# A change to a kernel

A Trainium2 kernel in raw Bass. Each change is traced through the code before it is run; then its result is given, and at the end why.

## The inputs

From the reference program:

~~~python
D_MODEL = 1024
BATCH = 1
SEQ = 256
DEPTH = 2
GRID_W = 64
CTX_LEN = 256
CHUNK = 64
SHORT_CONV = 3
GLA_HEADS = 4
GLA_DK = 128
GLA_DV = 256
GLA_GATE_RANK = 16
GLA_GATE_TAU = 16.0
SSD_HEADS = 16
SSD_HEADDIM = 64
SSD_STATE = 128
SSD_GROUPS = 2
DT_MIN = 0.001
DT_MAX = 0.1
CONF_CH = D_MODEL
CONF_KERNEL = 31
GDN_HEADS = 8
GDN_DK = 128
GDN_DV = 128
N_EXPERTS = 16
EC_CAPACITY = 2
EXPERT_FF = D_MODEL
GLA_QK = GLA_HEADS * GLA_DK
GLA_V = GLA_HEADS * GLA_DV
SSD_INNER = SSD_HEADS * SSD_HEADDIM
SSD_BC = SSD_GROUPS * SSD_STATE
GDN_QK = GDN_HEADS * GDN_DK
GDN_V = GDN_HEADS * GDN_DV
AB_SPLITS = (GLA_QK, GLA_QK, GLA_V, GLA_V, 2 * GLA_GATE_RANK, SSD_INNER, SSD_INNER, SSD_BC, SSD_BC, 2 * SSD_HEADS)
IN_AB = 2 * GLA_QK + 2 * GLA_V + 2 * GLA_GATE_RANK + 2 * SSD_INNER + 2 * SSD_BC + 2 * SSD_HEADS
AB_MIX = GLA_V + SSD_INNER
CD_SPLITS = (CONF_CH, CONF_CH, GDN_QK, GDN_QK, GDN_V, GDN_V, 2 * GDN_HEADS, 2 * GDN_HEADS)
CD_MIX = CONF_CH + GDN_V
~~~

The reference program's inputs, by name, type and shape:

~~~text
x: float32 [1, 256, 1024]
c: float32 [1, 1024]
ctx: float32 [1, 256, 1024]
c_ctx: float32 [1024]
mod_w: float32 [2, 1024, 6144]
mod_b: float32 [2, 6144]
norm1_g: float32 [2, 1024]
norm2_g: float32 [2, 1024]
ab_w_in: float32 [1, 1024, 5696]
ab_b_in: float32 [1, 5696]
ab_w_out: float32 [1, 2048, 1024]
ab_b_out: float32 [1, 1024]
gla_w_gate2: float32 [1, 2, 16, 512]
gla_b_gate2: float32 [1, 2, 512]
gla_norm_g: float32 [1, 1024]
ssd_conv_w: float32 [1, 3, 1536]
ssd_conv_b: float32 [1, 1536]
ssd_dt_bias: float32 [1, 2, 16]
ssd_a_log: float32 [1, 2, 16]
ssd_d: float32 [1, 16]
ssd_norm_g: float32 [1, 1024]
cd_w_in: float32 [1, 1024, 6176]
cd_b_in: float32 [1, 6176]
cd_w_out: float32 [1, 2048, 1024]
cd_b_out: float32 [1, 1024]
conf_dw_w: float32 [1, 31, 1024]
conf_dw_b: float32 [1, 1024]
conf_ln_g: float32 [1, 1024]
conf_ln_b: float32 [1, 1024]
gdn_conv_w: float32 [1, 3, 3072]
gdn_a_log: float32 [1, 2, 8]
gdn_dt_bias: float32 [1, 2, 8]
gdn_norm_g: float32 [1, 1024]
moe_router: float32 [2, 1024, 16]
moe_w1: float32 [2, 16, 1024, 1024]
moe_w3: float32 [2, 16, 1024, 1024]
moe_w2: float32 [2, 16, 1024, 1024]
final_norm_g: float32 [1024]
~~~

## The kernel

This version passes the check below. Parts that the changes do not touch are left out, as marked.

~~~python
from contextlib import ExitStack
import concourse.bass as bass
from concourse import mybir
ALU = mybir.AluOpType
ACT = mybir.ActivationFunctionType
F32 = mybir.dt.float32
I32 = mybir.dt.int32
BF16 = mybir.dt.bfloat16
AX = mybir.AxisListType
P = 128
D = 1024
KD = D // P
SEQ = 256
T = 2 * SEQ
NT = T // P
# ... lines 16 to 69 left out
def weight_groups():
# ... lines 71 to 74 left out
    scale, half = mod(0, 1), mod(0, 2)
# ... lines 76 to 95 left out
        for n, (stage, i, dmas) in enumerate(self.groups):
# ... lines 97 to 101 left out
def hybrid_backbone(nc, A, out):
    rg = Ring()
    assert tuple(rg.place[rg.first[f"moe{layer}"]] % RING for layer in range(2)) == MOE_SLOT
    with ExitStack() as ctx:
        def sem(name):
            return ctx.enter_context(nc.semaphore(name))
        def sb(name, shape, dt=F32, stack=ctx):
            return stack.enter_context(nc.sbuf_tensor(name, shape, dt))
        bank01 = ctx.enter_context(nc.psum_tensor("bank01", [P, 2, 512], F32))
        bank23 = ctx.enter_context(nc.psum_tensor("bank23", [P, 2, 512], F32))
        ps = [bank01[:, 0, :], bank01[:, 1, :], bank23[:, 0, :], bank23[:, 1, :]] \
# ... lines 113 to 115 left out
        hT = sb("hT", [P, KD, T])
        cols = sb("cols", [P, NCOLS])
        modT = sb("modT", [P, 2, 12, 4, 2])
# ... lines 119 to 126 stand in the diff
        rstd = sb("rstd", [P, T])
        iota1 = sb("iota1", [P, CAP])
# ... lines 129 to 137 left out
        with ExitStack() as st:
# ... lines 139 to 161 left out
            with ExitStack() as s2:
                zmix = sb("zmix", [P, 8, T], F32, s2)
                xs_t = sb("xs_t", [P, 8, NT, P], F32, s2)
                bmc = sb("bmc", [P, 2, T], F32, s2)
                cmc = sb("cmc", [P, 2, T], F32, s2)
# ... lines 167 to 170 left out
                row1 = sb("row1", [P, T], F32, s2)
                sqb = sb("sqb", [P, T], F32, s2)
# ... lines 173 to 179 stand in the diff
                ws = [hT[:, 4, :], hT[:, 5, :]]
                states = [[s_in[:, 0, :], s_in[:, 1, :]], [s_in[:, 2, :], small[:, :]]]
                squared = [sqb[:, :], hT[:, 4, :], hT[:, 5, :], mrow[:, :]]
# ... lines 183 to 257 left out
        consts_in = sem("consts_in")
        consts_made = sem("consts_made")
        S = {}
        def sg(name):
# ... lines 262 to 267 stand in the diff
                eng.drain().then_inc(sg(name), 1)
        def slot(n):
# ... lines 270 to 273 left out
        def load_experts(sp, first, layer):
            last = 12 * Q - 1
            order = [(gi, q) for gi in range(12 * Q) for q in range(4) if (gi, q) not in SPARE[layer] + EARLY]
            def part(gi, c0, n):
                return A["moe_w"][layer, gi, :, c0:c0 + n]
# ... lines 279 to 281 left out
            def free(gi, q):
                g, k = order[order.index((gi, q)) - 4 * RING]
                if k == 3:
                    sp.wait_ge(w_used, first + g + 1)
# ... lines 286 to 292 stand in the diff
                sp.wait_ge(sg("htok_turned"), 2 * NT)
                sp.dma_start(hT[:, :, :].rearrange("p k t -> p (k t)"), part(RING, 0, 4096)).then_inc(spare_in, 16)
            else:
# ... lines 296 to 303 left out
                sp.dma_start(hT[:, :, 0:SEQ], part(RING, 0, 2048).rearrange("p (k t) -> p k t", t=SEQ)).then_inc(spare_in, 16)
# ... lines 305 to 312 left out
                sp.dma_start(hT[:, :, SEQ:T], part(RING, 2048, 2048).rearrange("p (k t) -> p k t", t=SEQ)).then_inc(spare_in, 16)
# ... lines 314 to 322 left out
        def load_group(sp, n, stage, i):
            s, got = rg.place[n] % RING, landed[n % RING]
            if stage.startswith("mod"):
                layer, r = int(stage[3]), int(stage[4])
                sp.dma_start(ring[:, s, :, :].rearrange("p g n -> p (g n)"), A["mod_w"][layer, r, i]).then_inc(got, 16)
            elif stage in ("gla", "ssd", "cd"):
                w = A["cd_w"] if stage == "cd" else A["ab_w"]
                base, count = {"gla": (0, 25), "ssd": (25, 20), "cd": (0, 49)}[stage]
                m = 1 if stage == "gla" and i == 0 else min(8, count - i)
                sp.dma_start(ring[:, s, :, :].rearrange("p a (b n) -> p (a b) n", b=2)[:, 0:m, :],
                             w[base + i:base + i + m].rearrange("c p n -> p c n")).then_inc(got, 16)
# ... lines 334 to 437 left out
        def norm_tokens(cw, g):
            n = cw // 4
            return slice(T - cw + n * g, T - cw + n * g + n)
# ... lines 441 to 444 left out
                eng.wait_ge(sg("h_ready"), (KD + NORM_ACT * (i - 1) if i else 0) + k + 1)
        def out_scaled_at(layer, c):
# ... lines 447 to 452 stand in the diff
            sp.dma_start(x[:, :, :], A["xT"].rearrange("(k p) t -> p k t", p=P)).then_inc(consts_in, 16)
            for n, (stage, i, dmas) in enumerate(rg.groups):
                if stage in ("moe0", "moe1"):
# ... lines 456 to 469 stand in the diff
            def group_in(n):
                pe.wait_ge(landed[n % RING], rg.landed[n])
            def keep_warm(n, bank):
                for _ in range(n):
                    mm(ps[bank][:, 0:P], ident[:, :], ident[:, :], start=True, stop=True, skip_group_check=True)
            def modulation_rows(layer, r, halves=(0, 1)):
# ... lines 476 to 479 left out
                for kh in halves:
# ... lines 481 to 485 left out
                    for k in range(4):
                        for g in range(4):
                            last = mm(ps[6][32 * g:32 * g + 32, :], act_c[:, 4 * kh + k, :], w[:, g, k, :],
                                      start=(kh == 0 and k == 0), stop=(kh == 1 and k == 3),
                                      tile_position=(0, 32 * g))
# ... lines 491 to 495 left out
            def modulation_turn(layer, r):
# ... lines 497 to 499 left out
                if layer or r:
                    pe.wait_ge(sg("mod_added"), 3 * layer + r)
# ... lines 502 to 539 left out
            def gla_gate(n):
                h, d = n // 2, n % 2
                if n == 0:
                    pe.wait_ge(consts_in, 80)
# ... lines 544 to 659 left out
            def gla():
                def turn_and_match(n, d):
# ... lines 662 to 664 left out
                    for t in range(NT):
                        tt = slice(t * P, (t + 1) * P)
                        last = mm(ps[1][:, tt], K0[d][:, tt], QG[n % 3][:, tt], start=True, stop=True, skip_group_check=True)
                    last.then_inc(sg("gla_att"), 1)
                def direction(h, d, more):
# ... lines 670 to 672 left out
                    for c in range(NC):
                        b = 64 * (c % 2)
                        last = mm(gla_kv_at(c), kdt[b:b + 64, c // 2, :],
                                  g_v[b:b + 64, bass.ds(2 * h, 2), c // 2, :], start=True, stop=True, skip_group_check=True,
                                  tile_position=(b, 0))
# ... lines 678 to 687 left out
                    for c in range(NC):
# ... lines 689 to 691 left out
                        last = mm(ps[6 + c // 4][b:b + 64, 256 * (c // 2 % 2):256 * (c // 2 % 2) + 256],
                                  QG[n % 3][:, 64 * c:64 * c + 64], sS[:, c, :], start=False, stop=True, skip_group_check=True,
                                  tile_position=(0, b))
# ... lines 695 to 704 left out
                for h in range(GH):
# ... lines 706 to 710 left out
                    for e in range(2):
                        for t in range(NT):
                            src = (g_q if t < 2 else g_k)[:, h, (t % 2) * 256 + e * P:(t % 2) * 256 + e * P + P]
                            last = nc.tensor.transpose(ps[2 * (h % 2) + e][:, t * P:(t + 1) * P], src, ident[:, :])
                    last.then_inc(sg("head_turned"), 1)
            def ssd_gates():
                pe.wait_ge(sg("turn_copied"), counts_ssd)
                pe.wait_ge(sg("conv_silu"), 12)
# ... lines 719 to 726 stand in the diff
                    nc.tensor.transpose(ps[0][:, t * P:(t + 1) * P], dtc[:, t * P:(t + 1) * P], ident[:, :])
                    nc.tensor.transpose(ps[1][:, t * P:(t + 1) * P], ac[:, t * P:(t + 1) * P], ident[:, :])
# ... lines 729 to 752 stand in the diff
                    if v:
                        pe.wait_ge(sg("ssd_ws"), v)
                    mm(ps[6], bm_t[:, g, ssd_order(d, i), :], wv[v % 2], start=True, stop=True).then_inc(sg("kv"), 1)
                def item_inter(v):
                    g, d, i = SSD_ITEMS[v]
                    pe.wait_ge(sg("ssd_state"), v + 1)
                    mm(ps[6], cmc[:, g, tiles[ssd_order(d, i + 1)]], states[d][i % 2], start=True, stop=True).then_inc(sg("ssd_inter"), 1)
                def item_add(v):
# ... lines 761 to 764 left out
                    for c in range(4):
                        last = mm(ps[c][:, tiles[ssd_order(d, i + 1)]], ws[v % 2][:, c * P:(c + 1) * P], ident[:, :],
                                  start=(v % 6 == 0), stop=True, skip_group_check=True)
                    last.then_inc(sg("ssd_acc"), 1)
                def outputs(k, q):
# ... lines 770 to 773 left out
                    if k == 4 and q == 0:
                        pe.wait_ge(sg("ssd_skip"), 2)
# ... lines 776 to 797 stand in the diff
                        item_add(SSD_ACC[z])
                    outputs(k, q)
                    if z - 1 in SSD_KV:
# ... lines 801 to 806 stand in the diff
                pe.wait_ge(sg("gate_cums"), 2)
                pe.wait_ge(sg("mod_added"), 5)
                for t in range(NT):
                    nc.tensor.transpose(ps[7][:, t * P:(t + 1) * P], gcb[:, t * P:(t + 1) * P], ident[:, :])
                mm(ps[6][:, 0:256], ones[:, :], albuf2, start=True, stop=True).then_inc(sg("gate_cums_turned"), 1)
            def gdn():
                tiles = [slice(t * P, (t + 1) * P) for t in range(NT)]
                half = [slice(0, 64), slice(64, 128)]
# ... lines 815 to 817 left out
                def level_r(p, l):
# ... lines 819 to 825 left out
                    for d in range(2):
                        for t in range(NT):
                            if l < 6:
                                for hf in ((0, 1), (1, 0))[d]:
                                    r = half[hf]
                                    last = mm(U4[r, d ^ hf, t, :], S[r, d, t, r], H[r, d ^ hf, t, :], start=True, stop=True,
                                              skip_group_check=True, tile_position=(64 * hf, 64 * hf))
                            else:
                                to, of = half[d], half[1 - d]
                                last = mm(U4[to, d, t, :], S[of, d, t, to], H[of, 1, t, :], start=True, stop=True,
                                          skip_group_check=True, tile_position=(64 - 64 * d, 64 * d))
                    last.then_inc(sg("gdn_R"), 1)
                def level_p(p, l):
# ... lines 839 to 846 left out
                    for d in range(2):
                        for t in range(NT):
                            if l < 6:
                                for hf in ((0, 1), (1, 0))[d]:
                                    r, v = half[hf], d ^ hf
                                    last = mm(P4[r, v, t, :], H[r, v, t, :], Rs[r, v, t, :], start=True, stop=True,
                                              skip_group_check=True, tile_position=(64 * hf, 64 * hf))
                            else:
                                r = half[d]
                                last = mm(P4[r, d, t, :], H[r, 0, t, :], Rs[r, d, t, :], start=True, stop=True,
                                          skip_group_check=True, tile_position=(64 * d, 64 * d))
# ... lines 858 to 975 left out
                def fill(it, n):
# ... lines 977 to 1062 left out
            def out_projection_ab():
                def product(v, n):
                    bank, half, k0, right, start = {1: (0, 0, 0, [mixA[:, k, 0:SEQ] for k in range(8)], True),
# ... lines 1066 to 1116 left out
            def route(layer, streams):
                tiles = [t for t in range(NT) if t // 2 in streams]
# ... lines 1119 to 1140 left out
                nc.tensor.transpose(ps[3][:, 0:P], lgT, ident[:, :]).then_inc(sg("logits_turned"), 1)
# ... lines 1142 to 1156 left out
            def experts(layer, streams):
                first = rg.first[f"moe{layer}"]
                def gather(q, b):
                    if q >= Q or b >= 2 * len(streams):
                        return
                    half, s = b // len(streams), streams[b % len(streams)]
# ... lines 1163 to 1191 left out
                def product(q, gi, kh, lhs, banks, ks=range(4)):
# ... lines 1193 to 1198 left out
                    for k in ks:
# ... lines 1200 to 1208 left out
                        for s in streams:
                            for j in range(4):
                                last = mm(ps[banks + s][32 * j:32 * j + 32, :], lhs[s][:, 4 * kh + k, 32 * j:32 * j + 32],
                                          piece(g, k, j), start=(kh == 0 and k == 0), stop=(kh == 1 and k == 3),
                                          tile_position=(0, 32 * j))
# ... lines 1214 to 1234 left out
                def turn_gates(u):
                    if u >= 2 * len(streams):
                        return
                    s, half = streams[u // 2], u % 2
# ... lines 1239 to 1338 left out
        def _(act):
# ... lines 1340 to 1348 left out
            def norm(i, layer, which, cw):
                if i == 0:
                    act.wait_ge(consts_in, 48)
                    for k in range(KD // 2):
                        A_(hT[:, k, T - cw:T], x[:, k, T - cw:T], ACT.Square).then_inc(sg("norm_squared"), 1)
# ... lines 1354 to 1362 left out
                for k in range(NORM_ACT if i else KD):
                    act.wait_ge(sg("norm_scaled"), 8 * i + k + 1)
                    for s in range(2):
# ... lines 1366 to 1368 left out
                        last = A_(hT[:, k, cc], hT[:, k, cc], ACT.Identity, bias=mod(layer, 3 * which, k, s),
                                  scale=afac[:, layer, which, k, s:s + 1])
                    last.then_inc(sg("h_ready"), 1)
            def gla_exps(n):
# ... lines 1373 to 1379 left out
                A_(K1[d], K1[d], ACT.Exp, scale=1.0 / 16).then_inc(sg("gla_exps"), 1)
            def gla_logits(n):
                h, d = n // 2, n % 2
                act.wait_ge(sg("gla_gz"), n + 1)
                A_(gz, ps[6 + n % 2][:, :], ACT.Identity, bias=col("gla_bg", 4 * d + h)).then_inc(sg("gla_z"), 1)
            def gla_softplus(n):
# ... lines 1386 to 1390 left out
                A_(gl, gu, ACT.Ln, bias=1.0).then_inc(sg("gla_lnz"), 1)
# ... lines 1392 to 1397 left out
            def finish_conv(p, dest, conv_bias):
# ... lines 1399 to 1401 left out
                A_(to, conv_sum(p)[:, p["c0"]:T], ACT.Silu, bias=conv_bias(p)).then_inc(sg("conv_silu"), 1)
# ... lines 1403 to 1414 left out
            def project_gla(dest):
                p = PLAN["gla"][0]
                act.wait_ge(sg("proj_done"), 1)
                A_(dest(p), ps[0][:, :], ACT.Identity, bias=p["bias"]).then_inc(sg("proj_evacuated"), 1)
# ... lines 1419 to 1450 left out
            def project(made, dest, conv_bias=None, between=None):
                waiting = None
                for j, p in enumerate(made):
                    bank, c0 = ps[p["no"] % 4], p["c0"]
                    act.wait_ge(sg("proj_done"), p["no"] + 1 - 4 * len(PAIRS))
                    if p["how"] == "conv":
# ... lines 1457 to 1462 left out
                        A_(conv_pad(p)[:, s0:2, 1:SEQ + 1], bank[:, c0:T].rearrange("p (s t) -> p s t", t=SEQ), ACT.Identity,
                           bias=p["bias"]).then_inc(sg("proj_evacuated"), 1)
                        act.drain().then_inc(sg("conv_in"), 1)
                    elif p["how"] in ("gate", "glu"):
# ... lines 1467 to 1469 left out
                        A_(gsig[i % 2] if p["how"] == "gate" else gval[i % 2], bank[:, SEQ:T],
                           ACT.Sigmoid if p["how"] == "gate" else ACT.Identity, bias=p["bias"]).then_inc(sg("proj_evacuated"), 1)
                        if p["how"] == "glu":
                            act.drain().then_inc(sg("glu_in"), 1)
                    else:
                        A_(dest(p), bank[:, c0:T], ACT.Silu if p["how"] == "silu" else ACT.Identity,
                           bias=p["bias"]).then_inc(sg("proj_evacuated"), 1)
# ... lines 1477 to 1485 left out
            def gate_softplus(j):
# ... lines 1487 to 1490 left out
                if j == 30:
# ... lines 1492 to 1494 left out
                    A_(ekd, ekd, ACT.Exp).then_inc(sg("gate_exps"), 1)
# ... lines 1496 to 1505 left out
                if j == 6:
                    act.wait_ge(sg("sp_abs"), 2)
                    A_(alogx[0:64, :], cols[0:64, COL_AT["gdn_alog"]:COL_AT["gdn_alog"] + 1], ACT.Exp)
                    A_(g_u[0:64, :], g_u[0:64, :], ACT.Exp, scale=-1.0).then_inc(sg("sp_u"), 1)
# ... lines 1510 to 1512 left out
            def gdn():
# ... lines 1514 to 1534 left out
                def decay(n, d):
# ... lines 1536 to 1543 left out
                    A_(e, e, ACT.Exp, scale=-1.0).then_inc(sg("gdn_E"), 1)
# ... lines 1545 to 1608 left out
                for k in range(KD):
                    act.wait_ge(sg("conf_scaled"), k + 1)
                    A_(conf[:, k, :], conf[:, k, :], ACT.Silu, bias=col("conf_bb", k), scale=col("conf_g", k)).then_inc(sg("conf_done"), 1)
# ... lines 1612 to 1629 left out
            def route(layer, streams):
                n = 2 * len(streams)
                for m in range(2 * n):
# ... lines 1633 to 1635 left out
                    if m == 1:
                        act.wait_ge(sg("logits_shifted"), layer + 1)
                        A_(aff[:, NT - n:NT, :], aff[:, NT - n:NT, :], ACT.Exp).then_inc(sg("aff_exp"), 1)
            def experts(layer, streams):
                def gather(q, b):
                    if q >= Q or b >= 2 * len(streams):
                        return
                    half, s = b // len(streams), streams[b % len(streams)]
# ... lines 1644 to 1681 left out
                for dt in range(KD):
                    act.wait_ge(sg("moe_added"), 8 * (Q * layer + Q - 1) + dt + 1)
                    A_(hT[:, dt, cc], x[:, dt, cc], ACT.Square).then_inc(sg("norm_squared"), 1)
            def ssd_softplus(j):
                if j == 6:
                    act.wait_ge(sg("sp_abs"), 1)
                    A_(alog_e[64:128, :], cols[64:128, COL_AT["ssd_alog"]:COL_AT["ssd_alog"] + 1], ACT.Exp)
                    A_(sp_u[64:128, :], sp_u[64:128, :], ACT.Exp, scale=-1.0).then_inc(sg("sp_u"), 1)
# ... lines 1690 to 1692 left out
            def ssd_gates():
                act.wait_ge(sg("gate_gap"), 1)
                A_(albuf[:, :, :], albuf[:, :, :], ACT.Ln)
                A_(eal[:, :, :], ps[2][:, 0:256].rearrange("p (t r) -> p t r", t=NT), ACT.Exp)
                A_(cdec[:, :, :], acT[:, :, :], ACT.Exp)
# ... lines 1698 to 1714 stand in the diff
                        act.wait_ge(sg("ssd_sums"), c - 3)
                    A_(squared[c % 4], zmix[:, c, :], ACT.Square).then_inc(sg("ssd_squares"), 1)
# ... lines 1717 to 1758 left out
            def dest(p):
# ... lines 1760 to 1765 left out
                return {"q": g_q, "k": g_k, "r": mixA, "z": zmix, "bm": bmc, "cm": cmc}[p["kind"]][:, p["i"], :]
            def ssd_conv_bias(p):
                return col("ssd_cb", {"xs": 0, "bm": 8, "cm": 10}[p["kind"]] + p["i"])
            act.dma_start(dsk[:, :], A["ssd_d"].broadcast_to([P, SH])).then_inc(consts_in, 16)
            act.wait_ge(consts_in, 48)
# ... lines 1771 to 1773 left out
            act.dma_start(w2p[:, :, :], A["w2p"]).then_inc(consts_in, 16)
            act.dma_start(vbias[:, :, :].rearrange("p e c -> p (e c)"), A["gla_bv"].broadcast_to([P, 8 * P])).then_inc(consts_in, 16)
# ... lines 1776 to 1778 left out
            act.dma_start(router[:, :, :], A["router"][0]).then_inc(sg("router_in"), 16)
            act.wait_ge(sg("conv_pads"), 1)
            project_ssd(dest, ssd_conv_bias)
# ... lines 1782 to 1788 stand in the diff
            route(0, (0, 1))
            experts(0, (0, 1))
# ... lines 1791 to 1794 left out
            act.dma_start(router[:, :, :], A["router"][1]).then_inc(sg("router_in"), 16)
# ... lines 1796 to 1803 left out
        def _(dve):
            V = nc.vector
            def modulation(layer, r):
                dve.wait_ge(sg("mod_turned"), 3 * layer + r + 1)
                src = ps[7][:, :].rearrange("p (q g s) -> p g q s", q=4, g=4)[:, :, :, 0:2]
                bias = col(f"mod_b{layer}", 16 * r, 16).rearrange("p (g q) -> p g q", g=4).unsqueeze(3).broadcast_to([P, 4, 4, 2])
                V.tensor_tensor(modT[:, layer, 4 * r:4 * r + 4, :, :], src, bias, ALU.add)
                dve.drain().then_inc(sg("mod_added"), 1)
# ... lines 1812 to 1816 left out
            def squares(cw):
                for k in range(KD // 2, KD):
                    xk = x[:, k, T - cw:T]
                    V.tensor_tensor(hT[:, k, T - cw:T], xk, xk, ALU.mult).then_inc(sg("norm_squares2"), 1)
# ... lines 1821 to 1827 left out
            def norm(i, cw):
# ... lines 1829 to 1832 left out
                for k in range(KD):
                    V.tensor_tensor(hT[:, k, c0:T], x[:, k, c0:T], norm_bank(i)[:, 0:cw], ALU.mult).then_inc(sg("norm_scaled"), 1)
# ... lines 1835 to 1887 left out
            def pair_sum(u, n, dest):
# ... lines 1889 to 1894 left out
                V.scalar_tensor_tensor(to, pair_banks(u)[bank], p["bias"], src, ALU.add, ALU.add).then_inc(sg("pair_out"), 1)
# ... lines 1896 to 1982 left out
            def gate_softplus(j):
# ... lines 1984 to 1986 left out
                if j == 25:
                    dve.wait_ge(sg("gate_cums_turned"), 2)
# ... lines 1989 to 2017 left out
                if j == 20:
# ... lines 2019 to 2025 left out
                    last.then_inc(sg("gate_cums"), 1)
# ... lines 2027 to 2038 left out
            def gdn():
                tiles = [slice(t * P, (t + 1) * P) for t in range(NT)]
                half = [slice(0, 64), slice(64, 128)]
                def order(i, d):
                    return (1, 0, 3, 2)[i] if d else i
                def keys(n):
# ... lines 2045 to 2050 left out
                    V.tensor_tensor(k_t[:, n, :, :], k_t[:, n, :, :],
                                    skT[:, :, 0, n:n + 1].broadcast_to([P, NT, P]), ALU.mult).then_inc(sg("gdn_Kt"), 1)
# ... lines 2053 to 2057 left out
                def level(p, l):
# ... lines 2059 to 2062 left out
                    for mask, to, name in ((hmask, Hb[(l + 1) % 3], "gdn_H"), (fmask, Fb[p % 2], "gdn_F")):
                        V.copy_predicated(to, mask[:, l, :].unsqueeze(1).unsqueeze(1).broadcast_to([P, 2, NT, 64]), P4).then_inc(sg(name), 1)
# ... lines 2065 to 2080 left out
                def near(n, d):
# ... lines 2082 to 2190 left out
                for g in range(4):
                    og2 = q_t[:, 2 * g:2 * g + 2, :, :]
                    V.tensor_tensor(og2, og2, onr[:, 2 * g:2 * g + 2, :].unsqueeze(3).broadcast_to([P, 2, 2, P]), ALU.mult).then_inc(sg("head_normed"), 1)
# ... lines 2194 to 2205 left out
            def out_projection_ab():
                def mix(to, a, b):
                    return V.tensor_tensor(to, a, b, ALU.subtract)
                lat, ctx_ = slice(SEQ, T), slice(0, SEQ)
                dve.drain()
                dve.wait_ge(sg("weights_mixed"), out_mixed(0, 0))
                t1 = [v[:, :, :].rearrange("p a (b t) -> p (a b) t", t=SEQ) for v in (bmc, cmc)]
                t2 = bm_t[:, :, :, :].rearrange("p a (b t) c -> p (a b) (t c)", b=2)
                mix(t2, zmix[:, 0:4, lat], t1[0])
                for j, v in enumerate((s_in[:, 2, :], row1[:, :])):
                    mix(v.rearrange("p (a t) -> p a t", t=SEQ), zmix[:, 4 + 2 * j:6 + 2 * j, lat], t1[1][:, 2 * j:2 * j + 2, :])
                dve.drain().then_inc(sg("pair_out"), 1)
                for k in range(8):
                    mix(mixed_out[4][k], zmix[:, k, ctx_], mixed_out[2][k])
# ... lines 2220 to 2226 stand in the diff
                        y = s_in[:, n // 2, SEQ * (n % 2):SEQ * (n % 2) + SEQ]
                        dve.wait_ge(sg("prod_done"), out_product(v, product))
# ... lines 2229 to 2233 left out
                        last = V.tensor_tensor(hT[:, c, cc], x[:, c, cc], x[:, c, cc], ALU.mult)
# ... lines 2235 to 2237 left out
            def out_projection(layer, streams, bias):
                for s in streams:
                    for h in range(2):
                        last = V.tensor_tensor(gbias[:, 4 * h:4 * h + 4, s], modT[:, layer, 4 + h, :, s], col(bias, 4 * h, 4), ALU.mult)
                last.then_inc(sg("out_bias"), 1)
                for c in range(8):
# ... lines 2244 to 2247 left out
                    V.tensor_tensor(hT[:, c, cc], x[:, c, cc], x[:, c, cc], ALU.mult).then_inc(sg("norm_squared"), 1)
                dve.drain().then_inc(sg("x_ready"), 1)
            def route(layer, streams):
# ... lines 2251 to 2305 left out
                for i, s in enumerate(streams):
                    for half in range(2):
                        dve.wait_ge(sg("gates_turned"), 4 * layer + 2 * i + half + 1)
                        V.tensor_copy(gateT[:, s, 2 * half:2 * half + 2, :], ps[5 + half][:, :].rearrange("p (q t) -> p q t", q=2)).then_inc(sg("gates_copied"), 1)
# ... lines 2310 to 2350 left out
            def ssd_step():
# ... lines 2352 to 2355 left out
                V.memset(ac[:, :], 0.0)
# ... lines 2357 to 2359 left out
            def ssd_softplus():
                rows = slice(64, 128)
# ... lines 2362 to 2364 left out
                V.tensor_tensor_scan(ac[64:96, :], rst128[64:96, :], sp_w[64:96, :], 0.0, ALU.mult, ALU.add)
                V.tensor_tensor_scan(ac[96:128, ::-1], rst128[96:128, :], sp_w[96:128, ::-1], 0.0, ALU.mult, ALU.add)
            def ssd_sums():
                dve.drain()
                for t in range(NT):
                    for d in range(2):
                        e = t * P + edge(d)
# ... lines 2372 to 2386 stand in the diff
                modulation(0, 2)
            def ssd():
# ... lines 2389 to 2401 stand in the diff
                    if v >= 4:
                        dve.wait_ge(sg("ssd_inter"), v - 3)
# ... lines 2404 to 2411 left out
                def item_scale(v):
                    g, d, i = SSD_ITEMS[v]
                    if v >= 2:
                        dve.wait_ge(sg("ssd_acc"), v - 1)
                    dve.wait_ge(sg("ssd_inter"), v + 1)
# ... lines 2417 to 2423 stand in the diff
                    V.tensor_scalar(rstd[:, :], ps[6 - 2 * g], 1.0 / 512, 1e-6, ALU.mult, ALU.add).then_inc(sg("root_in"), 1)
                def scale(g):
# ... lines 2426 to 2431 left out
                for z in range(-4, 33):
                    k, q = z // 4, z % 4
                    for c in SSD_EVAC.get(z, []):
                        gate(c)
# ... lines 2436 to 2442 stand in the diff
                scale(0)
                mean(1)
                scale(1)
            def gla():
                def direction(n):
# ... lines 2448 to 2450 left out
                    V.copy_predicated(attm[:, d, :, :], m_gla[:, d:d + 1, :].broadcast_to([P, NT, P]),
# ... lines 2452 to 2493 left out
            dve.wait_ge(consts_in, 48)
# ... lines 2495 to 2520 left out
        def _(pool):
            G = nc.gpsimd
# ... lines 2523 to 2530 stand in the diff
            G.iota(iota1[:, :], [[1, CAP]], base=1, channel_multiplier=0, allow_small_or_imprecise_dtypes=True)
            pool.drain()
            G.memset(rst64[:, :].rearrange("p (c j) -> p c j", j=CH)[:, :, 0:1], 0.0)
# ... lines 2534 to 2544 stand in the diff
            pool.drain()
# ... lines 2546 to 2560 left out
            def mix_h():
                c, l = slice(0, SEQ), slice(SEQ, T)
                t1, t2, t4, t3 = [t_ssd[4 * n:4 * n + 4] for n in range(4)]
                pool.wait_ge(sg("gla_o"), 2 * GH)
                for to, a, b in ((t1, [hT[:, k, l] for k in range(4)], [hT[:, k, c] for k in range(4)]),
                                 (t2, [hT[:, 4 + k, l] for k in range(4)], t1), (t4, [hT[:, 4 + k, c] for k in range(4)], t2),
                                 (t3, [hT[:, 4 + k, l] for k in range(4)], [hT[:, k, l] for k in range(4)])):
# ... lines 2568 to 2570 left out
            def mix_out():
                for v, n in OUT_MIX:
# ... lines 2573 to 2579 stand in the diff
                            last = G.tensor_tensor(to[:, :, :].rearrange("p a (b t) -> p (a b) t", t=SEQ), m[:, :, SEQ:T], m[:, :, 0:SEQ], ALU.subtract)
                    elif n == 1:
                        pool.wait_ge(landed[(rg.first["about"] + v // 2) % RING], rg.landed[rg.first["about"] + v // 2])
                        last = G.tensor_tensor(a21, a21, a22, ALU.add)
                    elif n == 2:
# ... lines 2585 to 2587 left out
                    elif n == 4:
# ... lines 2589 to 2595 left out
            def gla_values():
                pool.wait_ge(consts_in, 80)
# ... lines 2598 to 2603 left out
            def ssd():
                def skip_blocks(g):
                    G.tensor_tensor(dskI[:, 8 * g:8 * g + 8, :], ident[:, :].unsqueeze(1).broadcast_to([P, 8, P]),
                                    dsk[:, 8 * g:8 * g + 8].unsqueeze(2).broadcast_to([P, 8, P]), ALU.mult).then_inc(sg("ssd_skip"), 1)
                pool.wait_ge(sg("gate_gap"), 1)
                pool.wait_ge(sg("ssd_weights"), 1)
# ... lines 2610 to 2621 left out
            def gdn_masks():
                at = gts[:, :, :, :, :].rearrange("p i t d h -> p (i t d h)")
                blk, near, prev, m = at[:, 0:P], at[:, P:P + 64], at[:, P + 64:P + 128], at[:, P + 128:P + 192]
                G.memset(emask[:, :, :], 1.0)
                pool.drain()
                for d in range(2):
                    sign = 1 - 2 * d
                    G.affine_select(out=emask[:, d, :], in_=emask[:, d, :], compare_op=ALU.is_ge, fill=0.0, base=0,
                                    pattern=[[sign, P]], channel_multiplier=-sign)
# ... lines 2631 to 2666 left out
            def gdn():
# ... lines 2668 to 2694 left out
                def masked_decay(n):
# ... lines 2696 to 2700 left out
                    G.tensor_tensor(aqk[n % 3].rearrange("p (d t c) -> p d t c", d=2, t=2), ES[n % 2][:, :, 2:4, :],
                                    emask[:, :, :].unsqueeze(2).broadcast_to([P, 2, 2, P]), ALU.mult).then_inc(sg("gdn_EM"), 1)
                def decayed_queries(n):
# ... lines 2704 to 2707 left out
                    G.tensor_tensor(q, q, qc.unsqueeze(1).broadcast_to([P, 2, SEQ]), ALU.mult).then_inc(sg("gdn_qcs"), 1)
# ... lines 2709 to 2740 left out
def pack_columns(np, a):
# ... lines 2742 to 2745 left out
    def tiles(vec, order, place):
        for j, (kind, i) in enumerate(order):
# ... lines 2748 to 2792 left out
    for j, (kind, i) in enumerate(order):
# ... lines 2794 to 2804 left out
    for gi, (name, half, kh) in enumerate(MOE_ORDER):
# ... lines 2806 to 2843 left out
~~~

## The check

Each version is built for the chip and then run in the instruction-level simulator with its race detector on. The run must end, and the outputs must be finite and agree with the reference within bounds. A version can fail by a data race, a semaphore race, a deadlock, NaN or inf, wrong values, a read of memory that it has not written, or a refusal by the build. The simulator fills memory that was never written with NaN and refuses most reads of bytes that still belong to an earlier tile.

## Change 1, to the kernel above

~~~diff
--- before.py
+++ after.py
@@ -119,8 +119,7 @@
         afac = sb("afac", [P, 2, 2, KD, 2])
         ident = sb("ident", [P, P])
         ones = sb("ones", [P, P])
-        m_far = sb("m_far", [P, 2, P], BF16)
-        identb = sb("identb", [P, P], BF16)
+        past = sb("past", [P, 2, P])
         rst64 = sb("rst64", [P, T])
         rst128 = sb("rst128", [P, T])
         small = sb("small", [P, T])
@@ -173,7 +172,7 @@
                 dtT, acT, dtw, cdec, eal, albuf, nacT = [sb(f"ssd_g{i}", [P, NT, 64], F32, s2) for i in range(7)]
                 alog_e = sb("alog_e", [P, 1], F32, s2)
                 dtc, ac, sp_w, sp_l, sp_z, sp_u = [x[:, i, :] for i in range(6)]
-                cbs = [x[:, 6, :], x[:, 7, :]]
+                cbs = [[x[:, 6, :], x[:, 7, :]], [bmc[:, 0, :], bmc[:, 1, :]]]
                 mats = [x[:, i, :] for i in (0, 2, 3, 4, 5)] + [row1[:, :], hT[:, 6, :], hT[:, 7, :]]
                 dskI = hT[:, 0:4, :].rearrange("p a (b c) -> p (a b) c", c=P)
                 wv = [mrow[:, :], rstd[:, :]]
@@ -262,6 +261,7 @@
             if name not in S:
                 S[name] = sem(name)
             return S[name]
+        ssd_rows = nc.dram_tensor("ssd_rows", (64, T), F32, kind="Internal").ap()
         block = ctx.enter_context(nc.Block())
         def prime(eng, name):
             for _ in range(2):
@@ -286,7 +286,7 @@
                 else:
                     sp.wait_ge(sg("quarter_used"), 36 * Q * layer + 3 * g + k + 1)
             if layer == 0:
-                sp.wait_ge(sg("ssd_y"), 8)
+                sp.wait_ge(sg("ssd_y"), 16)
                 sp.dma_start(early[:, :], part(last, 0, 4096)).then_inc(early_in, 16)
                 for gi in range(RING):
                     whole(gi)
@@ -447,6 +447,17 @@
             return (k_t[:, c % 2, :, :].rearrange("p t c -> p (t c)") if layer else s_in[:, c % 2, :])
         def gathered(layer, streams, q, b):
             return 16 * layer + 2 * len(streams) * q + b
+        def rows_out(sp):
+            sp.wait_ge(sg("gate_cums"), 1)
+            sp.dma_start(ssd_rows, ac[64:128, :]).then_inc(sg("dram_written"), 16)
+            sp.wait_ge(sg("dram_written"), 16)
+            sp.wait_ge(sg("gate_cums_turned"), 1)
+        def decay_rows(sp, k, d):
+            if k >= 2:
+                sp.wait_ge(sg("ssd_y"), 2 * k - 3 + d)
+            for hp in range(2):
+                r = 32 * d + 2 * k + hp
+                sp.dma_start(mats[(4 * k + 2 * d + hp) % 8], ssd_rows[r:r + 1, :].broadcast_to([P, T])).then_inc(sg(f"ssd_row{2 * (k % 2) + d}"), 16)
         @block.sync
         def _(sp):
             sp.dma_start(cols[:, :], A["cols"]).then_inc(consts_in, 16)
@@ -456,14 +467,23 @@
                     if i == 0:
                         load_experts(sp, n, int(stage[3]))
                     continue
+                if (stage, i) == ("about", 4):
+                    rows_out(sp)
+                    for k in range(2):
+                        for d in range(2):
+                            decay_rows(sp, k, d)
+                if (stage, i) == ("mod10", 0):
+                    for k in range(2, 8):
+                        for d in range(2):
+                            decay_rows(sp, k, d)
                 if n >= RING:
                     sp.wait_ge(w_used, n - RING + 1)
                 load_group(sp, n, stage, i)
             for half in range(2):
                 sp.wait_ge(sg("out_ready"), half + 1)
                 sp.dma_start(out.rearrange("(k p) t -> p k t", p=P)[:, 4 * half:4 * half + 4, :],
-                             hT[:, 4 * half:4 * half + 4, SEQ:T]).then_inc(sg("out_written"), 16)
-            sp.wait_ge(sg("out_written"), 32)
+                             hT[:, 4 * half:4 * half + 4, SEQ:T]).then_inc(sg("dram_written"), 16)
+            sp.wait_ge(sg("dram_written"), 48)
         @block.tensor
         def _(pe):
             mm = nc.tensor.matmul
@@ -719,8 +739,7 @@
                 for g in range(2):
                     for t in range(NT):
                         tt = slice(t * P, (t + 1) * P)
-                        last = mm(ps[4 + g][:, tt], bmc[:, g, tt], cmc[:, g, tt], start=True, stop=True, skip_group_check=True)
-                    last.then_inc(sg("ssd_cb"), 1)
+                        mm(ps[4 + g][:, tt], bmc[:, g, tt], cmc[:, g, tt], start=True, stop=True, skip_group_check=True)
                 pe.wait_ge(sg("gate_cums"), 1)
                 pe.wait_ge(sg("pair_out"), summed(4 * len(PAIRS)))
                 for t in range(NT):
@@ -729,24 +748,6 @@
                 mm(ps[2][:, 0:256], ones[:, :], albuf[:, :, :], start=True, stop=True).then_inc(sg("gate_cums_turned"), 1)
             def ssd():
                 tiles = [slice(t * P, (t + 1) * P) for t in range(NT)]
-                def spreads(k, hp):
-                    if k >= 8:
-                        return
-                    if k == 0 and hp == 0:
-                        pe.wait_ge(sg("ssd_weights"), 1)
-                    for d in range(2):
-                        u = 4 * k + 2 * hp + d
-                        if u >= 3:
-                            pe.wait_ge(sg("ssd_decay"), u - 2)
-                        elif u == 2:
-                            pe.wait_ge(sg("mod_added"), 3)
-                        r = slice(64 + 32 * d, 96 + 32 * d)
-                        mm(ps[(4, 5, 7)[u % 3]], ident[r, 64 + 32 * d + 2 * k + hp:65 + 32 * d + 2 * k + hp].broadcast_to([32, P]), ac[r, :],
-                           start=True, stop=False, tile_position=(64 + 32 * d, 0))
-                    for d in range(2):
-                        u = 4 * k + 2 * hp + d
-                        mm(ps[(4, 5, 7)[u % 3]].rearrange("p (t i) -> p t i", t=NT), identb[:, :], m_far[:, d:d + 1, :].broadcast_to([P, NT, P]),
-                           start=False, stop=True).then_inc(sg("ssd_bc"), 1)
                 def item_kv(v):
                     g, d, i = SSD_ITEMS[v]
                     pe.wait_ge(sg("ssd_wv"), v + 1)
@@ -776,22 +777,21 @@
                     for n in range(3 * q, 3 * q + 3):
                         kind, t = n // 4, n % 4
                         if kind and t == 0:
-                            pe.wait_ge(sg("ssd_mat"), 4 * k + 2 + kind)
+                            pe.wait_ge(sg("ssd_mat"), 4 * k + 2 * kind)
                         for hp in range(2):
                             half = slice(64 * hp, 64 * hp + 64)
-                            right = mats[(4 * k + 2 * hp + kind - 1) % 8][:, tiles[t]] if kind else dskI[:, 2 * k + hp, :]
+                            right = mats[(4 * k + 2 * kind - 2 + hp) % 8][:, tiles[t]] if kind else dskI[:, 2 * k + hp, :]
                             last = mm(ps[k % 4][half, tiles[t]], xs_t[:, k, t, half], right, start=False, stop=True,
                                       skip_group_check=True, tile_position=(0, 64 * hp))
+                        if n == 7:
+                            last.then_inc(sg("ssd_y"), 1)
                     if q == 3:
                         last.then_inc(sg("ssd_y"), 1)
                 def square_sum(c):
                     pe.wait_ge(sg("ssd_squares"), c + 1)
                     mm(ps[6 if c < 4 else 4], ones[:, :], squared[c % 4], start=(c % 4 == 0), stop=(c % 4 == 3)).then_inc(sg("ssd_sums"), 1)
-                pe.wait_ge(sg("ssd_cbm"), 2)
                 for z in range(-4, 32):
                     k, q = z // 4, z % 4
-                    if q < 2:
-                        spreads(k + 1, q)
                     if z in SSD_KV:
                         item_kv(SSD_KV[z])
                     if z in SSD_ACC:
@@ -801,6 +801,7 @@
                         item_inter(SSD_KV[z - 1])
                     if z >= 28:
                         square_sum(z - 28)
+                pe.wait_ge(sg("mod_added"), 3)
                 for c in range(4, 7):
                     square_sum(c)
             def gdn_gates():
@@ -1698,17 +1699,22 @@
                 A_(dtw[:, :, :], dtw[:, :, :], ACT.Exp).then_inc(sg("gate_exps"), 1)
                 modulation(0, 2)
             def ssd():
+                act.wait_ge(sg("ssd_weights"), 1)
                 for k in range(8):
-                    for hp in range(2):
-                        for d in range(2):
-                            u, r = 4 * k + 2 * hp + d, 32 * d + 2 * k + hp
-                            act.wait_ge(sg("ssd_bc"), u + 1)
-                            if k >= 2:
-                                act.wait_ge(sg("ssd_y"), k - 1)
-                            for t in range(NT):
-                                last = A_(mats[u % 8][:, t * P:t * P + P], ps[(4, 5, 7)[u % 3]][:, t * P:t * P + P], ACT.Exp,
-                                          bias=nacT[:, t, r:r + 1])
-                            last.then_inc(sg("ssd_decay"), 1)
+                    for d in range(2):
+                        act.wait_ge(sg(f"ssd_row{2 * (k % 2) + d}"), 32 * (k // 2 + 1))
+                        u, r = 4 * k + 2 * d, 32 * d + 2 * k
+                        far, near = [[mats[(u + hp) % 8][:, t * P:t * P + P] for t in range(NT)] for hp in (1, 0)]
+                        for t in range(NT):
+                            A_(far[t], far[t], ACT.Abs, bias=acT[:, t, r + 1:r + 2], scale=-1.0)
+                        act.drain()
+                        for t in range(NT):
+                            last = A_(far[t], far[t], ACT.Exp, bias=albuf[:, t, r + 1:r + 2], scale=-1.0)
+                        last.then_inc(sg("ssd_decay"), 1)
+                        act.wait_ge(sg("ssd_bounded"), 2 * k + d + 1)
+                        for t in range(NT):
+                            last = A_(near[t], near[t], ACT.Exp, bias=nacT[:, t, r:r + 1])
+                        last.then_inc(sg("ssd_decay"), 1)
                 def square(c):
                     act.wait_ge(sg("ssd_gated"), c + 1)
                     if c >= 4:
@@ -1782,7 +1788,7 @@
             ssd_gates()
             ssd()
             act.wait_ge(sg("head_mixed"), GH + 2)
-            act.dma_start(x[:, :, :], A["xT"].rearrange("(k p) t -> p k t", p=P)).then_inc(sg("x_again"), 16)
+            act.dma_start(x[:, :, :], A["xT"].rearrange("(k p) t -> p k t", p=P)).then_inc(consts_in, 16)
             out_projection_ab()
             norm(1, 0, 1, T)
             modulation(1, 0)
@@ -2220,7 +2226,7 @@
                 dve.drain().then_inc(sg("pair_out"), 1)
                 mix(mixA[:, :, lat], zmix[:, :, lat], mixA[:, :, lat])
                 dve.drain().then_inc(sg("pair_out"), 1)
-                dve.wait_ge(sg("x_again"), 16)
+                dve.wait_ge(consts_in, 96)
                 for v in range(4):
                     for n, (half, s, bank, product, copy) in enumerate(((0, 0, 2, 2, 1), (0, 1, 1, 3, 6), (1, 1, 0, 7, 5), (1, 0, 0, 7, 4))):
                         c, cc = 2 * v + half, slice(SEQ * s, SEQ * s + SEQ)
@@ -2372,15 +2378,16 @@
                         last = V.tensor_scalar(albuf[:, t, 32 * d:32 * d + 32], ident[:, 64 + 32 * d:96 + 32 * d], ac[:, e:e + 1], None, ALU.mult)
                 last.then_inc(sg("gate_cums"), 1)
             def ssd_gates():
-                for g in range(2):
-                    dve.wait_ge(sg("ssd_cb"), g + 1)
-                    V.tensor_copy(cbs[g], ps[4 + g]).then_inc(sg("ssd_cbm"), 1)
                 dve.wait_ge(sg("gate_cums_turned"), 1)
                 V.tensor_copy(dtT[:, :, :], ps[0][:, :].rearrange("p (t r) -> p t r", t=NT)[:, :, 64:128])
                 V.tensor_copy(acT[:, :, :], ps[1][:, :].rearrange("p (t r) -> p t r", t=NT)[:, :, 64:128])
                 V.tensor_scalar(albuf[:, :, :], ps[0][:, :].rearrange("p (t r) -> p t r", t=NT)[:, :, 64:128], TINY, None, ALU.add)
                 dve.drain()
                 V.tensor_tensor(dtw[:, :, :], ps[2][:, 0:256].rearrange("p (t r) -> p t r", t=NT), acT[:, :, :], ALU.subtract).then_inc(sg("gate_gap"), 1)
+                for g in range(2):
+                    for d in range(2):
+                        V.tensor_tensor(cbs[g][d].rearrange("p (t i) -> p t i", t=NT), ps[4 + g].rearrange("p (t i) -> p t i", t=NT),
+                                        past[:, d:d + 1, :].broadcast_to([P, NT, P]), ALU.mult)
                 dve.wait_ge(sg("gate_exps"), 1)
                 V.tensor_tensor(nacT[:, :, :], albuf[:, :, :], acT[:, :, :], ALU.subtract)
                 V.tensor_tensor(dtw[:, :, :], dtw[:, :, :], dtT[:, :, :], ALU.mult).then_inc(sg("ssd_weights"), 1)
@@ -2389,13 +2396,19 @@
                 def over(v, g, d, t):
                     r0 = 32 * d + 8 * g
                     return v[:, t, r0:r0 + 8].rearrange("p (c a) -> p c a", a=2).unsqueeze(3).broadcast_to([P, 4, 2, 64])
-                def matrices(k, hp):
+                def matrices(k, d):
                     if k >= 8:
                         return
-                    for d in range(2):
-                        u = 4 * k + 2 * hp + d
-                        dve.wait_ge(sg("ssd_decay"), u + 1)
-                        V.tensor_tensor(mats[u % 8], mats[u % 8], cbs[k // 4], ALU.mult).then_inc(sg("ssd_mat"), 1)
+                    u = 4 * k + 2 * d
+                    for n, hp in enumerate((1, 0)):
+                        dve.wait_ge(sg("ssd_decay"), u + n + 1)
+                        V.tensor_tensor(mats[(u + hp) % 8], mats[(u + hp) % 8], cbs[k // 4][d], ALU.mult).then_inc(sg("ssd_mat"), 1)
+                def bounded(k, d):
+                    if k >= 8:
+                        return
+                    m, r = mats[(4 * k + 2 * d) % 8].rearrange("p (t i) -> p t i", t=NT), 32 * d + 2 * k
+                    dve.wait_ge(sg(f"ssd_row{2 * (k % 2) + d}"), 32 * (k // 2 + 1))
+                    V.tensor_tensor(m, m, acT[:, :, r:r + 1].broadcast_to([P, NT, P]), ALU.min).then_inc(sg("ssd_bounded"), 1)
                 def item_state(v):
                     g, d, i = SSD_ITEMS[v]
                     new, old = states[d][i % 2], states[d][1 - i % 2]
@@ -2417,7 +2430,7 @@
                     V.tensor_tensor(heads(ws[v % 2]), heads(ps[6]), over(cdec, g, d, ssd_order(d, i + 1)), ALU.mult).then_inc(sg("ssd_ws"), 1)
                 def gate(c):
                     dve.wait_ge(sg("ssd_acc"), 6 * (c // 4 + 1))
-                    dve.wait_ge(sg("ssd_y"), c + 1)
+                    dve.wait_ge(sg("ssd_y"), 2 * c + 2)
                     V.tensor_tensor(zmix[:, c, :], zmix[:, c, :], ps[c % 4], ALU.mult).then_inc(sg("ssd_gated"), 1)
                 def mean(g):
                     dve.wait_ge(sg("ssd_sums"), 4 * g + 4)
@@ -2436,7 +2449,11 @@
                     if z in SSD_KV:
                         item_state(SSD_KV[z])
                     if q in (1, 2):
-                        matrices(k + 1, q - 1)
+                        bounded(k + 1, q - 1)
+                    if q == 3:
+                        matrices(k + 1, 0)
+                    if q == 0 and k >= 0:
+                        matrices(k, 1)
                     if z - 1 in SSD_KV:
                         item_scale(SSD_KV[z - 1])
                 mean(0)
@@ -2523,8 +2540,7 @@
             G.memset(act_c[:, :, :], 0.0)
             G.memset(ident[:, :], 0.0)
             G.memset(ones[:, :], 1.0)
-            G.memset(identb[:, :], 0.0)
-            G.memset(m_far[:, :, :], 0.0)
+            G.memset(past[:, :, :], 1.0)
             G.memset(m_gla[:, :, :], 1)
             G.memset(rst64[:, :], 1.0)
             G.memset(rst128[:, :], 1.0)
@@ -2534,11 +2550,9 @@
             G.memset(rst128[:, :].rearrange("p (c j) -> p c j", j=P)[:, :, 0:1], 0.0)
             G.affine_select(out=ident[:, :], in_=ident[:, :], compare_op=ALU.not_equal, fill=1.0, base=0,
                             pattern=[[-1, P]], channel_multiplier=1)
-            G.affine_select(out=identb[:, :], in_=identb[:, :], compare_op=ALU.not_equal, fill=1.0, base=0,
-                            pattern=[[-1, P]], channel_multiplier=1)
             for d in range(2):
                 sign = 1 - 2 * d
-                G.affine_select(out=m_far[:, d, :], in_=m_far[:, d, :], compare_op=ALU.is_ge, fill=-1e30, base=0,
+                G.affine_select(out=past[:, d, :], in_=past[:, d, :], compare_op=ALU.is_ge, fill=0.0, base=0,
                                 pattern=[[sign, P]], channel_multiplier=-sign)
                 G.affine_select(out=m_gla[:, d, :], in_=m_gla[:, d, :], compare_op=ALU.is_ge, fill=0, base=0,
                                 pattern=[[sign, P]], channel_multiplier=-sign)
@@ -2573,7 +2587,7 @@
                     wa, wb = out_weights(2 * v), out_weights(2 * v + 1)
                     a11, a12, a21, a22 = wa[:, 0:8, :], wa[:, 8:16, :], wb[:, 0:8, :], wb[:, 8:16, :]
                     if n == 0:
-                        pool.wait_ge(sg("ssd_y"), 8)
+                        pool.wait_ge(sg("ssd_y"), 16)
                         pool.wait_ge(sg("ssd_gated"), 8)
                         for i, to in enumerate((bmc, cmc)):
                             m = mixA[:, 4 * i:4 * i + 4, :]
~~~

### Trace

1. Hunks in order.
 - `m_far` and `identb` give way to `past` [P,2,P] F32, a net 256 B more per partition.
 - `cbs` becomes a 2×2 list: x[:,6], x[:,7], bmc[:,0], bmc[:,1].
 - A DRAM tensor `ssd_rows` (64,T) is added.
 - The early expert load waits for `ssd_y` 16.
 - `rows_out` and `decay_rows` are added on SP, with `ssd_row0..3`; `out_written` becomes `dram_written`, ending at 48.
 - PE loses `ssd_cb`, `spreads`, the `ssd_cbm` wait and the `ssd_weights` wait; `ssd_y` rises twice per k; `mod_added` 3 is awaited later.
 - ACT computes the decays in place in `mats`.
 - `x_again` becomes `consts_in` 96.
 - DVE masks `cbs` from ps[4], ps[5], adds `bounded`, and reorders `matrices`.
 - Pool builds `past`; `mix_out` waits for 16.

2. `consts_in`: cols, xT and dsk give 48, and ACT waits for 48 before issuing w2p and vbias, which give 80. The reload makes 96. Could the reload meet an 80 wait? It is issued after `head_mixed` reaches GH+2, downstream of the GLA work whose `gla_gate` and `gla_values` waited for 80. DVE's 96 needs all six DMAs. Closed.

3. `dram_written`: the row store gives 16, which SP awaits before reading `ssd_rows`. The two output stores come later on SP, for 48. The DRAM read after write thus has the full completion wait that the Trainium skill's DMA page demands.

4. `ssd_y` count. In `outputs`, n runs 0..11 over q 0..3. At n=7 (q=2, kind 1, t=3) the hp=1 matmul increments; at n=11 the last one does. After block k the values are 2k+1 and 2k+2. `gate(c)` waits 2c+2, and the final users wait 16. These agree.

5. Slot reuse. `decay_rows(k,d)` writes mats (4k+2d+hp)%8, last used by k-2. For k=2, d=0 it waits 1: kind 1 of block 0 is finished, which read slots 0,1. For d=1 it waits 2: kind 2 is finished with slots 2,3. For k=7, d=1 it waits 12, the end of block 5. PE completes matmuls in program order, so the hp=0 reads are covered too.

6. `ssd_row{2*(k%2)+d}`: two DMAs give 32 per block, waits are 32, 64, 96, 128. Could k+2's pair mix with k's wait? The new pair needs PE's `ssd_y`, which needed `ssd_mat`, which needed ACT's and DVE's passed waits for k. No mixing.

7. Decay handshake. Block (k,d) has u=4k+2d. ACT's far tile hp=1 gives `ssd_decay` u+1, then after `ssd_bounded` 2k+d+1 the near tile hp=0 gives u+2. DVE's `bounded` calls run (0,0) at z=-3, (0,1) at z=-2, (1,0) at z=1: counts 1, 2, 3. `matrices` waits u+1 for hp=1 and u+2 for hp=0. PE needs 4k+2 for kind 1 and 4k+4 for kind 2; `matrices(k,0)` then `matrices(k,1)` give exactly these. Slots (4k+2kind-2+hp)%8 match. Abs to Exp in place has `act.drain()` between.

8. Does it deadlock? At z=4k+2, DVE waits for rows (k+1,1), which need `ssd_y` 2k, block k-1 finished at PE z=4k-1. Its matrices were made at DVE z≤4(k-1). The old code at z=4k+1 waited on ACT, itself waiting for that same block, so no new back edge to the state items appears. On SP, rows 0 and 1 go out at group ("about",4) and the rest before ("mod10",0). The group list is left out. `out_projection_ab` follows `ssd` on ACT and `modulation(1,0)` follows that, so both groups belong to work after `ssd`; nothing printed makes PE need them before block 5.

9. First writes to `mats`. SP waits `gate_cums` 1 and `gate_cums_turned` 1. Slot 0 is `dtc` (x[:,0]); PE's transposes read it before `gate_cums_turned`. Slots x2..x5 were softplus scratch feeding the scans before `gate_cums`. hT[6], hT[7] fed projections that precede on PE's in-order matmuls, and the Pool mixes feed those through `weights_mixed`. Earlier users of `row1` are left out. `ac` is x[:,1], outside `mats`, so it stays intact.

10. `cbs` in bmc for g=1. PE's last printed reads of bmc are the ps[4+g] products, before `gate_cums_turned`, which DVE awaits. `item_inter` reads only cmc. Pool rewrites bmc after `ssd_y` 16. PE's lost `ssd_cb` increment needs no successor, because the later increment on the same queue covers both products. DVE's read of `cbs` follows `ssd_decay`, downstream of `ssd_weights` from a later DVE instruction.

11. Removed PE waits. ps[0..3] are first overwritten by `item_add`, whose ws operand comes from DVE `item_scale`, after DVE's reads of ps[0..2] and after `gate_exps`, hence after ACT's eal read. The wait inside `item_add` is on left-out lines. ps[6] is guarded by `ssd_wv`. ps[4] is rewritten by `square_sum(4)` long after `ssd_mat`. ps[7] loses its writer `spreads`, and `mod_added` 3 still stands before PE leaves.

12. Values. r=32d+2k+hp indexes both `ssd_rows` and `acT`, whose columns are 64:128. Near: exp(min(a_i,a_j)+ln dt−a_j). Far: exp(−|a_j−a_i|+ln dt), reading `albuf` after ACT's Ln. In the past half a_i≤a_j, so both equal dt·exp(a_i−a_j); outside it they stay finite and `past` multiplies by 0. `past` keeps sign·(i−j)≥0, the same half as `m_far`. No inf times zero arises.

13. Legality. The `cbs` product has one PSUM input and an SBUF output, and DMA touches no PSUM. `past` is filled, drained, then selected, like its neighbours. The space total cannot be formed; growth is 256 B.

14. Forecast: every count and reuse met closes. The riskiest access is SP's DMA into `mats` while PE may still read them; `sp.wait_ge(sg("ssd_y"), 2 * k - 3 + d)` closes it. What is left rests on unseen lines: group order and old `row1` users. A pass is expected.

Verdict before the run: it passes the check (chance of passing: 80 in 100).

### Result

The version passed the check. It also gave the right result on a Trainium2 chip.

## Why change 1 passed

A near version produced NaN or inf:

~~~text
NonfiniteError: dt.float32@x_set:[[4096, 128], [1, 128]]_acted has 8124 nonfinite elements, 49.5849609375%
~~~

From that version to this one (the hunks that bear on the fault; 2 others are left out):

~~~diff
--- before.py
+++ after.py
@@ -1705,10 +1704,16 @@
                     for d in range(2):
                         act.wait_ge(sg(f"ssd_row{2 * (k % 2) + d}"), 32 * (k // 2 + 1))
-                        for hp in range(2):
-                            u, r = 4 * k + 2 * d + hp, 32 * d + 2 * k + hp
-                            for t in range(NT):
-                                m = mats[u % 8][:, t * P:t * P + P]
-                                last = A_(m, m, ACT.Exp, bias=nacT[:, t, r:r + 1])
-                            last.then_inc(sg("ssd_decay"), 1)
+                        u, r = 4 * k + 2 * d, 32 * d + 2 * k
+                        far, near = [[mats[(u + hp) % 8][:, t * P:t * P + P] for t in range(NT)] for hp in (1, 0)]
+                        for t in range(NT):
+                            A_(far[t], far[t], ACT.Abs, bias=acT[:, t, r + 1:r + 2], scale=-1.0)
+                        act.drain()
+                        for t in range(NT):
+                            last = A_(far[t], far[t], ACT.Exp, bias=albuf[:, t, r + 1:r + 2], scale=-1.0)
+                        last.then_inc(sg("ssd_decay"), 1)
+                        act.wait_ge(sg("ssd_bounded"), 2 * k + d + 1)
+                        for t in range(NT):
+                            last = A_(near[t], near[t], ACT.Exp, bias=nacT[:, t, r:r + 1])
+                        last.then_inc(sg("ssd_decay"), 1)
                 def square(c):
                     act.wait_ge(sg("ssd_gated"), c + 1)
@@ -2396,8 +2400,14 @@
                     if k >= 8:
                         return
-                    for hp in range(2):
-                        u = 4 * k + 2 * d + hp
-                        dve.wait_ge(sg("ssd_decay"), u + 1)
-                        V.scalar_tensor_tensor(mats[u % 8], mats[u % 8], 3e38, cbs[k // 4][d], ALU.min, ALU.mult).then_inc(sg("ssd_mat"), 1)
+                    u = 4 * k + 2 * d
+                    for n, hp in enumerate((1, 0)):
+                        dve.wait_ge(sg("ssd_decay"), u + n + 1)
+                        V.tensor_tensor(mats[(u + hp) % 8], mats[(u + hp) % 8], cbs[k // 4][d], ALU.mult).then_inc(sg("ssd_mat"), 1)
+                def bounded(k, d):
+                    if k >= 8:
+                        return
+                    m, r = mats[(4 * k + 2 * d) % 8].rearrange("p (t i) -> p t i", t=NT), 32 * d + 2 * k
+                    dve.wait_ge(sg(f"ssd_row{2 * (k % 2) + d}"), 32 * (k // 2 + 1))
+                    V.tensor_tensor(m, m, acT[:, :, r:r + 1].broadcast_to([P, NT, P]), ALU.min).then_inc(sg("ssd_bounded"), 1)
                 def item_state(v):
                     g, d, i = SSD_ITEMS[v]
@@ -2439,6 +2449,10 @@
                     if z in SSD_KV:
                         item_state(SSD_KV[z])
-                    if q in (2, 3):
-                        matrices(k + 1, q - 2)
+                    if q in (1, 2):
+                        bounded(k + 1, q - 1)
+                    if q == 3:
+                        matrices(k + 1, 0)
+                    if q == 0 and k >= 0:
+                        matrices(k, 1)
                     if z - 1 in SSD_KV:
                         item_scale(SSD_KV[z - 1])
~~~

The place where it could most easily break is the exponent outside the past half. Change 1 drops the -1e30 added in PSUM, so the rows loaded into `mats` carry both halves, and `past` masks only afterwards, by `ALU.mult` with `cbs`. An overflowed exponential there would be inf, and inf times the zero in `cbs` is NaN.

Two measures keep the exponent bounded before Exp. The far tile takes `ACT.Abs` of a_j − a_i and then `ACT.Exp` with `scale=-1.0` and bias `albuf`, so it is at most dt (plus TINY). The near tile is first cut by `V.tensor_tensor(m, m, acT[...], ALU.min)`, and ACT waits for `ssd_bounded` before its Exp with bias `nacT`. In the past half both leave dt·exp(a_i − a_j) unchanged.

The near version applied Exp to the raw rows and clamped afterwards with `3e38, ..., ALU.min, ALU.mult`. The message reports nonfinite elements in an output named `_acted`, 49.58% of its elements, close to the half outside the mask. That fits the check rejecting the activation result itself, before DVE's clamp could act; the exact tile is likely one of `mats`. The code decides the rule: bound the exponent, not its result.

The trace in hindsight. Step 12 decided it: far and near are bounded in the unwanted half, and "No inf times zero arises".

No printed line shows a step false. One claim is unproved: step 11 says ps[0..3] "are first overwritten by `item_add`", but `start=(v % 6 == 0)` is a flag and who writes first depends on left-out lines; the printed `dskI` products run with `start=False`, so the order rests on `SSD_ACC`, which is not printed.

Step 14 named the DMA reuse of `mats` as riskiest; the near version failed at the exponent instead.

Steps 8 and 9 rested on left-out lines (group order, old `row1` users); the pass settles those doubts for the simulator, and the chip run gave the right result.

To carry over. When a mask added before an exponential becomes a multiplication after it, check that the exponent is bounded in the masked half too, since a later clamp does not stop the exponential itself from overflowing.
